# A change to a kernel

A Trainium2 kernel in Tile. Each change is traced through the code before it is run; then its result is given, and at the end why.

## The inputs

From the reference program:

~~~python
D_MODEL = 1024
BATCH = 1
SEQ = 512
DEPTH = 2
N_A_LAYERS = DEPTH // 2
N_B_LAYERS = DEPTH - N_A_LAYERS
HEAD_DIM = 64
MIX_WIDTH = D_MODEL
MEM_HEADS = 4
MEM_WIDTH = MEM_HEADS * HEAD_DIM
N_MEM = 256
LRU_WIDTH = MIX_WIDTH - MEM_WIDTH
LRU_BLOCKS = 6
LRU_BLOCK = LRU_WIDTH // LRU_BLOCKS
CONV_WIDTH = 4
LRU_C = 8.0
SWA_Q_HEADS = (MIX_WIDTH - MEM_WIDTH) // HEAD_DIM
SWA_KV_HEADS = 4
SWA_GROUP = SWA_Q_HEADS // SWA_KV_HEADS
KV_WIDTH = SWA_KV_HEADS * HEAD_DIM
WINDOW = 128
BLOCK = 128
ROPE_DIM = HEAD_DIM // 4
ROPE_THETA = 500000.0
D_FF = -(-8 * D_MODEL // (3 * 256)) * 256
A_IN_WIDTH = 2 * LRU_WIDTH + MEM_WIDTH
B_IN_WIDTH = SWA_Q_HEADS * HEAD_DIM + MEM_WIDTH
EPS = 1e-6
NEG_INF = -1e30
DEPTH_2 = 1
GRID_W = 64
CTX_LEN = 256
D_MIX = D_MODEL
D_MLSTM = D_MIX // 2
MLSTM_HEADS = 4
MLSTM_DH = D_MLSTM // MLSTM_HEADS
QKV_BLOCK = 4
N_QKV_BLOCKS = D_MLSTM // QKV_BLOCK
CONV_K = 3
CHUNK = 128
D_FOURIER = D_MIX - D_MLSTM
FOURIER_GROUPS = 4
N_EXPERT_GROUPS = 4
def setup_inputs(seed=0):
    out = dict(first_inputs(seed))
    for name, value in second_inputs(seed + 1).items():
        if name != "x":
            out[name + "_2"] = value
    return out
def setup_inputs(seed=0):
    import zlib
    import numpy as np
    out = dict(_drawn_inputs(seed))
    spreads = {}
    factors = {'b_gate_r': 4.741,
     'b_gate_i': 3.34,
     'sinks': 3.397,
     'ctx_2': 2.859,
     'b_ada_2': 3.359,
     'g_pre_mix_2': 3.141,
     'g_post_mix_2': 3.848,
     'g_post_ffn_2': 8.0,
     'conv_b_2': 4.97,
     'mlstm_norm_w_2': 7.524,
     'mlstm_skip_2': 8.0,
     'b_router_group_2': 4.276,
     'b_router_expert_2': 8.0}
    for name, (base, spread) in spreads.items():
        noise = np.random.default_rng([zlib.crc32(name.encode()), seed]).standard_normal(out[name].shape)
        drawn = base * np.exp(spread * noise) if base else spread * noise
        out[name] = jnp.asarray(drawn.astype(out[name].dtype))
    for name, factor in factors.items():
        out[name] = (out[name] * factor).astype(out[name].dtype)
    return out
~~~

## The kernel

This version passes the check below. Parts that the changes do not touch are left out, as marked.

~~~python
import math
import numpy as np
import concourse.bass as bass
import concourse.tile as tile
from concourse import mybir
F32 = mybir.dt.float32
F32R = mybir.dt.float32r
I32 = mybir.dt.int32
AF = mybir.ActivationFunctionType
ALU = mybir.AluOpType
AX = mybir.AxisListType
PSUM = bass.MemoryType.PSUM
DRAM = bass.MemoryType.DRAM
P = 128
T = 512
D = 1024
NM = 256
DFF = 2816
EPS = 1e-6
NEG = -1e30
FFN_PARTS = [(0, 8), (8, 7), (15, 7)]
HEAD_ORDER = [0, 3, 1, 4, 2, 5, 6, 9, 7, 10, 8, 11]
Q_PERM = np.concatenate([np.arange(h * 64, h * 64 + 64) for h in HEAD_ORDER])
def _cols(v):
    return np.ascontiguousarray(v.reshape(-1, P).T)
def _feat(x):
    n = x.shape[0]
    return np.ascontiguousarray(x.T.reshape(-1, P, n).transpose(1, 0, 2))
def _wchunks(w, width=256):
    k, m = w.shape
    return np.ascontiguousarray(w.reshape(k // P, P, m // width, width).transpose(2, 1, 0, 3))
VEC = {}
CST = {}
CS1 = {}
CS2 = {}
NE = 16
ORDER_F = [0, 1, 2, 3, 4, 5]
ORDER_B = [1, 0, 5, 4, 3, 2]
def _pack(parts, table):
    at = 0
    out = []
    for name, a in parts:
        table[name] = (at, a.shape[1])
        at += a.shape[1]
        out.append(a)
    return np.ascontiguousarray(np.concatenate(out, 1))
def _consts():
# ... lines 48 to 52 left out
    C = np.ones((P, T), f)
    S = np.zeros((P, T), f)
# ... lines 55 to 77 left out
    def blk(x):
        return x.reshape(4, P, T).transpose(1, 0, 2).reshape(P, 4 * T).astype(f)
# ... lines 80 to 92 left out
def _consts3():
    f = np.float32
    m = np.arange(P)
    lt = (m[:, None] < m[None, :]).astype(f)
    io = np.broadcast_to(np.arange(4, dtype=f), (P, 4))
    eb = np.broadcast_to((np.arange(NE) * T).astype(f), (P, NE))
    return np.ascontiguousarray(np.concatenate([lt, io, eb], 1))
def _sincos():
    f = np.float32
    q = D // 4
    freq = (f(1.0) / (f(10000.0) ** (np.arange(q, dtype=f) / f(q)))).astype(f)
    rows, cols = T // 64, 64
    r = np.arange(rows, dtype=f)[:, None] * freq
    c = np.arange(cols, dtype=f)[:, None] * freq
    er = np.concatenate([np.sin(r), np.cos(r)], -1)
    ec = np.concatenate([np.sin(c), np.cos(c)], -1)
    emb = np.concatenate([np.broadcast_to(er[:, None], (rows, cols, D // 2)),
                          np.broadcast_to(ec[None], (rows, cols, D // 2))], -1)
    return emb.reshape(T, D).astype(f)
def _bdiag(w):
    out = np.zeros((4, P, P), w.dtype)
    w = w.reshape(4, 32, 4, 4)
    for b in range(32):
        out[:, 4 * b:4 * b + 4, 4 * b:4 * b + 4] = w[:, b]
    return np.ascontiguousarray(out.transpose(1, 0, 2))
def prep(i):
# ... lines 119 to 188 left out
    a["b_rt"] = np.ascontiguousarray(np.concatenate([i["b_router_group_2"][0], i["b_router_expert_2"][0]])[None])
    g = i["w_gate_2"][0].reshape(NE, 8, P, T)
    u = i["w_up_2"][0].reshape(NE, 8, P, T)
    a["w_gu"] = np.ascontiguousarray(np.concatenate([g, u], 3).transpose(0, 2, 1, 3))
    a["w_dn"] = np.ascontiguousarray(i["w_down_2"][0].reshape(NE, 4, P, D).transpose(0, 2, 1, 3))
    tab = D + np.arange(NE * T, dtype=np.int32)
    a["tab0"] = np.ascontiguousarray(tab.reshape(NE * T, 1))
    a["dest"] = np.ascontiguousarray(
        (np.arange(T, dtype=np.int32).reshape(4, P).T[:, :, None] * 2 + np.arange(2, dtype=np.int32)).reshape(P, 8))
    return a
class Kern:
    def __init__(self, tc, I, O, tap=None):
        self.tc, self.nc, self.I, self.O = tc, tc.nc, I, O
        self.tapf = tap
        self.fake = None
    def tap(self, name, ap):
        if self.tapf and name in self.O:
            self.nc.sync.dma_start(self.O[name], ap)
    def v(self, name):
        s, n = VEC[name]
        return self.vec[:, s:s + n]
    def c(self, name):
        if name in CST:
            s, n = CST[name]
            return self.cst[:, s:s + n]
        s, n = CS1[name]
        return self.cst1[:, s:s + n]
    def X1(self, shape, dt=F32):
        return self.px.tile([P, *shape], dt, name="X1")
    def split(self, hi, lo, src, scale=None):
        nc = self.nc
        if scale is None:
            nc.scalar.copy(hi, src)
            nc.vector.tensor_sub(lo, src, hi.bitcast(F32))
        else:
            nc.scalar.activation(hi, src, AF.Copy, scale=scale)
            nc.vector.scalar_tensor_tensor(lo, src, scale, hi.bitcast(F32), op0=ALU.mult, op1=ALU.subtract)
    def mm3(self, ps, wh, wl, xh, xl, start, stop):
        mm = self.nc.tensor.matmul
        mm(ps, lhsT=wh, rhs=xh, start=start, stop=False)
        mm(ps, lhsT=wh, rhs=xl, start=False, stop=False)
        mm(ps, lhsT=wl, rhs=xh, start=False, stop=stop)
    def wload(self, src, K, gain=None):
        nc = self.nc
        raw = self.pw.tile([P, K, 256], F32, name="wraw", bufs=self.rawb)
        nc.sync.dma_start(raw, src)
        out = []
        for k0 in range(0, K, 4):
            n = min(4, K - k0)
            hi = self.pw.tile([P, 4, 256], F32R, name="whi", bufs=self.wbufs)
            lo = self.pw.tile([P, 4, 256], F32R, name="wlo", bufs=self.wbufs)
            if gain is None:
                self.split(hi[:, :n], lo[:, :n], raw[:, k0:k0 + n])
            else:
                for k in range(n):
                    self.split(hi[:, k], lo[:, k], raw[:, k0 + k], gain[:, k0 + k:k0 + k + 1])
            out.append((hi, lo))
        return out
    def dense(self, chunks, K, xh, xl, N, evac, first=4, gain=None, order=None):
        M = len(chunks) * 2
# ... lines 249 to 252 left out
        while i < M:
# ... lines 254 to 257 left out
            for m in grp:
                if m // 2 not in loaded:
                    loaded[m // 2] = self.wload(chunks[m // 2], K, gain)
                ps.append(self.pps.tile([P, T], F32, name="mm", bufs=6))
            for k in range(K):
                for m, p in zip(grp, ps):
                    hi, lo = loaded[m // 2][k // 4]
                    o = (m % 2) * P
                    self.mm3(p[:, :N], hi[:, k % 4, o:o + P], lo[:, k % 4, o:o + P], xh[:, k, :N], xl[:, k, :N],
                             k == 0, k == K - 1)
            for m, p in zip(grp, ps):
                evac(m, p[:, :N])
    def rsqrt(self, y, x, w):
        nc = self.nc
        t = self.pt.tile([P, w], I32, name="rs_t", bufs=2)
        a = self.pt.tile([P, w], F32, name="rs_a", bufs=2)
        nc.vector.tensor_scalar(t, x.bitcast(I32), 1, None, op0=ALU.logical_shift_right)
        nc.vector.tensor_scalar(y.bitcast(I32), t, -1.0, 1597463007.0, op0=ALU.mult, op1=ALU.add)
        for _ in range(3):
            nc.vector.tensor_mul(a, y, y)
            nc.vector.scalar_tensor_tensor(a, a, -0.5, x, op0=ALU.mult, op1=ALU.mult)
            nc.vector.scalar_tensor_tensor(y, a, 1.5, y, op0=ALU.add, op1=ALU.mult)
    def rstd_row(self, accs, N, out, dim=D):
        nc = self.nc
        nt = N // P
        ps = self.pps.tile([P, T], F32, name="ax", bufs=2)
# ... lines 284 to 287 left out
        x = self.pt.tile([P, 4], F32, name="rs_x", bufs=2)
        y = self.pt.tile([P, 4], F32, name="rs_y", bufs=2)
        nc.vector.tensor_scalar(x[:, :nt], ps[:, :nt], 1.0 / dim, EPS, op0=ALU.mult, op1=ALU.add)
        self.rsqrt(y[:, :nt], x[:, :nt], nt)
        dg = self.pt.tile([P, 4, P], F32, name="tmp", bufs=self.tb)
        nc.vector.tensor_mul(dg[:, :nt], self.c("ident")[:, None, :].to_broadcast([P, nt, P]),
                             y[:, :nt, None].to_broadcast([P, nt, P]))
        ps2 = self.pps.tile([P, T], F32, name="ax", bufs=2)
        nc.tensor.matmul(ps2[:, :N], lhsT=self.ones, rhs=dg[:, :nt].rearrange("p a b -> p (a b)"), start=True, stop=True)
        nc.scalar.copy(out, ps2[:, :N])
    def tmp(self, n=T):
        t = self.pt.tile([P, T], F32, name="tmp", bufs=self.tb)
        return t[:, :n]
    def sq_acc(self, acc, src, first):
        nc = self.nc
        if first:
            nc.scalar.activation(acc, src, AF.Square)
        else:
            s = self.tmp(acc.shape[-1])
            nc.scalar.activation(s, src, AF.Square)
            nc.gpsimd.tensor_add(acc, acc, s)
    def acc_tile(self, n=T):
        t = self.pt.tile([P, T], F32, name="acc", bufs=2)
        return t[:, :n]
    def row_tile(self, n=T):
        t = self.pt.tile([P, T], F32, name="rrow", bufs=2)
        return t[:, :n]
    def post_norm(self, mix, acc, gain, h, next_gain, last=None):
# ... lines 316 to 319 left out
        if last is None:
            xh = self.p1.tile([P, 8, T], F32R, name="xh")
            xl = self.p1.tile([P, 8, T], F32R, name="xl")
        acc2 = self.acc_tile() if last is None else last
        for c in range(8):
            t = self.tmp()
            nc.vector.scalar_tensor_tensor(t, mix[:, c], gain[:, c:c + 1], rr, op0=ALU.mult, op1=ALU.mult)
            (nc.gpsimd if c % 2 else nc.vector).tensor_add(h[:, c], h[:, c], t)
            if last is None:
                self.split(xh[:, c], xl[:, c], h[:, c], None if next_gain is None else next_gain[:, c:c + 1])
            self.sq_acc(acc2, h[:, c], c == 0)
        if last is not None:
            return acc2
        rr2 = self.row_tile()
        self.rstd_row([acc2], T, rr2)
        return xh, xl, rr2
    def out_proj(self, chunks, yh, yl):
        mix = self.X1([8, T])
        acc = self.acc_tile()
        def evac(m, ps):
            self.sq_acc(acc, ps, m == 0)
            self.nc.vector.tensor_copy(mix[:, m], ps)
        self.dense(chunks, 8, yh, yl, T, evac)
        return mix, acc
    def ffn(self, l, xh, xl, rr):
# ... lines 345 to 348 left out
        for p, (s, n) in enumerate(FFN_PARTS):
            ah = self.p1.tile([P, 8, T], F32R, name="ah")
            al = self.p1.tile([P, 8, T], F32R, name="al")
            gt = {}
            def evac(m, ps):
                j = m // 2
                t = self.tmp()
                if m % 2 == 0:
                    nc.vector.tensor_mul(t, ps, rr)
                    nc.scalar.activation(t, t, AF.Silu)
                    gt[j] = t
                else:
                    nc.vector.tensor_mul(t, ps, rr)
                    (nc.gpsimd if j % 2 else nc.vector).tensor_mul(t, t, gt.pop(j))
                    self.split(ah[:, j], al[:, j], t)
            self.dense([self.I[f"w_fi{l}"][s + j] for j in range(n)], 8, xh, xl, T, evac, first=first)
            for _ in range(4):
# ... lines 366 to 368 left out
            def evac2(m, ps):
                if p == 0:
                    nc.vector.tensor_copy(mix[:, m], ps)
                else:
                    nc.vector.tensor_add(mix[:, m], mix[:, m], ps)
                if last:
                    self.sq_acc(acc, mix[:, m], m == 0)
            self.dense([self.I[f"w_fo{l}_{p}"][j] for j in range(4)], n, ah, al, T, evac2, first=2)
        return mix, acc
    def mem_kv(self):
# ... lines 379 to 381 left out
        mh = self.p1.tile([P, 8, NM], F32R, name="ah")
        ml = self.p1.tile([P, 8, NM], F32R, name="al")
# ... lines 384 to 390 left out
        for l in range(2):
            mk = self.p1.tile([P, 2, NM], F32, name=f"mk{l}")
            mv = self.p1.tile([P, 2, 256], F32, name=f"mv{l}")
            self.mk.append(mk)
            self.mv.append(mv)
            def evac(m, ps):
                if m < 2:
                    nc.vector.tensor_mul(mk[:, m], ps, rr)
                    return
                t = self.tmp(NM)
                nc.vector.tensor_mul(t, ps, rr)
                pt = self.pps.tile([P, T], F32, name="ax", bufs=2)
                for b in range(2):
                    nc.tensor.transpose(pt[:, b * P:(b + 1) * P], t[:, b * P:(b + 1) * P], self.c("ident"))
                nc.scalar.copy(mv[:, :, (m - 2) * P:(m - 1) * P], pt[:, :256].rearrange("p (b f) -> p b f", b=2))
            self.dense([self.I[f"w_mem{l}"][j] for j in range(2)], 8, mh, ml, NM, evac)
    def pv_evac(self, pls, yh, yl, c):
        for r, ps in enumerate(pls):
            s = slice(64 * r, 64 * r + 64)
            self.nc.scalar.copy(yh[s, c], ps[s])
            self.nc.vector.tensor_sub(yl[s, c], ps[s], yh[s, c].bitcast(F32))
    def mem_attn(self, l, mq, yh, yl):
        nc = self.nc
        mk, mv = self.mk[l], self.mv[l]
        for c in range(2):
            pts = [self.p1.tile([P, 2, T], F32, name="pT", bufs=2) for _ in range(2)]
            for tp in range(2):
                pss = [self.pps.tile([P, 2, NM], F32, name="mm", bufs=6) for _ in range(2)]
# ... lines 419 to 423 left out
                for r in range(2):
                    ps = pss[r]
                    st = self.pt.tile([P, 3, 2], F32, name="at_s", bufs=3)
                    nc.vector.reduce_max(st[:, 0], ps, axis=AX.X)
                    nc.vector.tensor_scalar(st[:, 0], st[:, 0], -0.125, None, op0=ALU.mult)
                    e = self.pt.tile([P, 2, NM], F32, name="tmp", bufs=self.tb)
# ... lines 430 to 433 left out
                    px = self.pps.tile([P, 2, 2, P], F32, name="ax", bufs=2)
# ... lines 435 to 440 left out
            for r in range(2):
                ps = self.pps.tile([P, T], F32, name="mm", bufs=6)
# ... lines 443 to 446 left out
    def log_sigmoid_cols(self, out, x, n):
        nc = self.nc
        t = self.p1.tile([P, 4, n], F32, name="ls")
# ... lines 450 to 462 left out
    def layer_a(self, h):
        nc = self.nc
        I = self.I
        xh = self.p1.tile([P, 8, T], F32R, name="xh")
        xl = self.p1.tile([P, 8, T], F32R, name="xl")
# ... lines 468 to 474 left out
        kv = self.p1.tile([P, 4, T], F32, name="kv")
        wg = kv[:, :3].rearrange("p a (b c) -> p (a b) c", b=4).rearrange("p (a j) c -> p a j c", j=2)
        nc.sync.dma_start(wg, I["w_gate"])
        lam = self.p1.tile([P, 3, 6], F32, name="lam")
# ... lines 479 to 481 left out
        hb = self.p1.tile([P, 2, 6], F32, name="hb")
# ... lines 483 to 486 left out
        sc = self.p1.tile([P, 8, T], F32, name="ah")
        av, vv, zv = {}, {}, {}
        mq = hs[:, 6:8]
        def lru1(c):
# ... lines 491 to 498 left out
            pr = [self.pps.tile([P, T], F32, name="ax", bufs=2) for _ in range(2)]
# ... lines 500 to 513 left out
        def lru2(c):
            z, v, a = zv[c], vv[c], av[c]
            nc.scalar.activation(z, z, AF.Sqrt)
            nc.vector.memset(z[:, 0:1], 1.0)
            nc.vector.scalar_tensor_tensor(v, v, 0.5, z, op0=ALU.mult, op1=ALU.mult)
            nc.vector.tensor_tensor_scan(hs[:, c], a, v, 0.0, op0=ALU.mult, op1=ALU.add)
        xrs = {}
        st = {}
        def evac(m, ps):
# ... lines 523 to 530 left out
            elif m < 8:
                nc.vector.tensor_mul(mq[:, m - 6], ps, rr)
                if m == 7:
                    st["yh"] = self.p1.tile([P, 8, T], F32R, name="ah")
                    st["yl"] = self.p1.tile([P, 8, T], F32R, name="al")
# ... lines 536 to 552 left out
    def rope(self, out, src):
        nc = self.nc
        ps = self.pps.tile([P, T], F32, name="ax", bufs=2)
        nc.tensor.matmul(ps, lhsT=self.c("perm"), rhs=src, start=True, stop=True)
        t = self.tmp()
        nc.vector.tensor_mul(t, ps, self.c("ropes"))
        nc.gpsimd.tensor_mul(out, src, self.c("ropec"))
        nc.gpsimd.tensor_add(out, out, t)
    def layer_b(self, h, xh, xl, rr, acc2):
        nc = self.nc
        I = self.I
        kv = self.p1.tile([P, 4, T], F32, name="kv")
        kT = kv[:, :2]
        vt = kv[:, 2:].rearrange("p a (b c) -> p (a b) c", b=2)
        sk = self.p1.tile([P, 12], F32, name="sk")
        nc.sync.dma_start(sk, I["sinks"].to_broadcast([P, 12]))
        def evac_kv(m, ps):
            t = self.tmp()
            nc.vector.tensor_mul(t, ps, rr)
            if m < 2:
                self.rope(kT[:, m], t)
                return
            pt = self.pps.tile([P, 4, P], F32, name="ax", bufs=2)
            for b in range(4):
                nc.tensor.transpose(pt[:, b], t[:, b * P:(b + 1) * P], self.c("ident"))
            nc.scalar.copy(vt[:, :, (m - 2) * P:(m - 1) * P], pt)
        self.dense([I["w_kv"][j] for j in range(2)], 8, xh, xl, T, evac_kv, gain=self.v("norm_kv"))
        qm = self.X1([8, T])
        yh = self.p1.tile([P, 8, T], F32R, name="ah")
        yl = self.p1.tile([P, 8, T], F32R, name="al")
        def swa(c):
            kc = c // 3
            pls = [self.pps.tile([P, T], F32, name="mm", bufs=6) for _ in range(2)]
            skc = sk[:, 2 * c:2 * c + 2]
            for np_ in range(2):
                pss = [self.pps.tile([P, 2, 256], F32, name="mm", bufs=6) for _ in range(2)]
# ... lines 589 to 595 left out
                for r in range(2):
                    ps = pss[r]
                    e = self.pt.tile([P, 2, 256], F32, name="tmp", bufs=self.tb)
                    st = self.pt.tile([P, 5, 2], F32, name="sw_s", bufs=3)
# ... lines 600 to 614 left out
                    px = self.pps.tile([P, 2, 2, P], F32, name="ax", bufs=2)
                    pT = self.pt.tile([P, 2, 2, P], F32, name="tmp", bufs=self.tb)
# ... lines 617 to 633 left out
        def evac_q(m, ps):
            if m >= 6:
                nc.vector.tensor_mul(qm[:, m], ps, rr)
                if m == 7:
                    self.mem_attn(1, qm[:, 6:8], yh, yl)
                return
            t = self.tmp()
            nc.vector.tensor_mul(t, ps, rr)
            self.rope(qm[:, m], t)
            swa(m)
# ... lines 644 to 649 left out
        for f in range(2):
            po = self.p1.tile([P, 4, T], F32, name="kv")
# ... lines 652 to 656 left out
    def c2(self, name):
        s, n = CS2[name]
        return self.cst2[:, s:s + n]
    def ada_start(self):
        nc = self.nc
        self.sc = self.pt.tile([P, 2, 8], F32, name="silc")
        for j, n in enumerate(("c", "c_ctx")):
            nc.scalar.activation(self.sc[:, j], self.v(n), AF.Silu)
        self.ada_next = 0
    def ada_step(self):
# ... lines 667 to 671 left out
        raw = self.pw.tile([P, 8, 256], F32, name="wraw", bufs=self.rawb)
        nc.sync.dma_start(raw, self.I["w_ada"][j])
        for w in range(2 if j < 8 else 1):
# ... lines 675 to 681 left out
            ps = self.pps.tile([P, T], F32, name="ax", bufs=2)
# ... lines 683 to 687 left out
            else:
                r, o = divmod((j - 8) * 256, D)
                ro = self.pt.tile([1, 3, 256], F32, name="rowt", bufs=1)
# ... lines 691 to 699 left out
    def conv3(self, out, x, n, st):
        nc = self.nc
        for c in range(4):
            y = self.tmp(n)
            nc.scalar.activation(y, x[:, c], AF.Identity, bias=self.v("conv_b_2")[:, c:c + 1],
                                 scale=self.v("conv2_w1")[:, c:c + 1])
            nc.vector.scalar_tensor_tensor(y[:, 1:], x[:, c, :n - 1], self.v("conv2_w0")[:, c:c + 1], y[:, 1:],
                                           op0=ALU.mult, op1=ALU.add)
            nc.vector.scalar_tensor_tensor(y[:, :n - 1], x[:, c, 1:], self.v("conv2_w2")[:, c:c + 1], y[:, :n - 1],
                                           op0=ALU.mult, op1=ALU.add)
            nc.scalar.activation(out[:, c], y, AF.Silu)
    def features(self, xm, act, n, q, k, v, G, c0):
        nc = self.nc
        for w, (src, dst) in enumerate(((act, q), (act, k), (xm, v))):
            for c in range(4):
                ps = self.pps.tile([P, T], F32, name="mm", bufs=6)
                nc.tensor.matmul(ps[:, :n], lhsT=self.wqkv[:, w, c], rhs=src[:, c], start=True, stop=True)
                nc.scalar.copy(dst[:, c], ps[:, :n])
        ps = self.pps.tile([P, T], F32, name="ax", bufs=2)
        for w, src in enumerate((q, k, v)):
# ... lines 720 to 726 left out
        for t in range(n // P):
            for src, dst in ((k, self.ktok), (v, self.vext)):
                px = self.pps.tile([P, 4, P], F32, name="mm", bufs=6)
# ... lines 730 to 732 left out
    def mix_in(self, h, acc):
        nc, tc, I = self.nc, self.tc, self.I
        gs = self.pm.tile([P, 2, 8], F32, name="gs")
        for w in range(2):
            nc.vector.scalar_tensor_tensor(gs[:, w], self.modc[:, w, 8:16], 1.0, self.v("g_pre_mix_2"),
                                           op0=ALU.add, op1=ALU.mult)
        def modulate(dh, dl, src, w, n, rr):
            for c in range(8):
                t = self.tmp(n)
                sh = self.modc[:, w, c:c + 1]
                nc.vector.scalar_tensor_tensor(t, src[:, c], gs[:, w, c:c + 1], rr, op0=ALU.mult, op1=ALU.mult)
                nc.scalar.activation(dh[:, c], t, AF.Identity, bias=sh)
                nc.vector.scalar_tensor_tensor(dl[:, c], t, sh, dh[:, c].bitcast(F32), op0=ALU.add, op1=ALU.subtract)
        with tc.tile_pool(name="pa", bufs=1) as pa, tc.tile_pool(name="pw2", bufs=1) as pw:
            self.pw = pw
            self.wqkv = pa.tile([P, 3, 4, P], F32, name="wqkv")
            nc.sync.dma_start(self.wqkv, I["w_qkv"])
            self.wif = pa.tile([P, 12, P], F32, name="wif")
            nc.sync.dma_start(self.wif, I["w_if"])
            wfo = self.pt.tile([P, 4, P], F32, name="tmp", bufs=self.tb)
            nc.sync.dma_start(wfo, I["w_four"])
            dftc = pa.tile([P, 2, P], F32, name="dftc")
            nc.sync.dma_start(dftc, I["dftc"])
            ab = pa.tile([P, 4, 2, P], F32, name="ab")
            for j in range(2):
                ps = self.pps.tile([P, 4, P], F32, name="mm", bufs=6)
                nc.tensor.matmul(ps, lhsT=dftc[:, j], rhs=wfo, start=True, stop=True)
                nc.scalar.copy(ab[:, :, j], ps)
            NC = 256
# ... lines 762 to 764 left out
            qkv = self.pm.tile([P, 3, 4, NC], F32, name="X2")
            c3 = self.pm.tile([P, 2, 8, NC], F32R, name="X3")
# ... lines 767 to 780 left out
            xl = self.pm.tile([P, 8, T], F32R, name="X2")
            modulate(xh, xl, h, 0, T, rr)
            xu = self.pm.tile([P, 2, 4, T], F32, name="X4")
            xm, u = xu[:, 0], xu[:, 1]
            def evac(m, ps):
                if m < 4:
                    nc.vector.tensor_copy(xm[:, m], ps)
                    if m == 3:
                        self.conv3(self.act, xm, T, None)
                elif m < 8:
                    nc.scalar.activation(self.sz[:, m - 4], ps, AF.Silu)
                else:
                    nc.vector.tensor_copy(u[:, m - 8], ps)
            self.dense([I["w_in2"][j] for j in range(6)], 8, xh, xl, T, evac)
            qk = self.pm.tile([P, 2, 4, T], F32, name="X2")
# ... lines 796 to 799 left out
            for t in range(4):
                for g in range(0, 4, 2):
                    ps = self.pps.tile([P, 2, 256], F32, name="mm", bufs=6)
# ... lines 803 to 806 left out
    def gate_rows(self, pb):
        nc = self.nc
        W = 768
        ig, f = self.G
        a01 = pb.tile([64, W], F32, name="gM")
        nc.sync.dma_start(a01, self.I["a01"][0:64])
        b = pb.tile([64, W], F32, name="gb")
        t = pb.tile([64, W], F32, name="gt")
        t1 = pb.tile([P, W], F32, name="gT1")
        t2 = pb.tile([P, W], F32, name="gT2")
        sm = pb.tile([64, 4, 6], F32, name="gsm")
# ... lines 818 to 824 left out
        M = pb.tile([64, W], F32, name="gM")
# ... lines 826 to 828 left out
        F, B = slice(0, 32), slice(32, 64)
# ... lines 830 to 853 left out
        dg = pb.tile([64, 8, 6], F32, name="gdg")
        nc.vector.tensor_mul(dg, self.c2("rowsel")[0:64, :, None].to_broadcast([64, 8, 6]),
                             dc[:, None, :].to_broadcast([64, 8, 6]))
        ps = self.pps.tile([P, T], F32, name="ax", bufs=2)
        nc.tensor.matmul(ps[:, :48], lhsT=self.ones[0:64], rhs=dg.rearrange("p a b -> p (a b)"), start=True, stop=True)
        self.decay = self.pk.tile([P, 8, 6], F32, name="decay")
        nc.vector.tensor_copy(self.decay, ps[:, :48].rearrange("p (a b) -> p a b", b=6))
        self.colt = self.pk.tile([P, 6, 2, P], F32, name="colt")
        for ch in range(6):
            px = self.pps.tile([P, 2, P], F32, name="ax", bufs=2)
# ... lines 864 to 866 left out
        self.mh = self.pk.tile([64, T], F32R, name="mh")
        self.ml = self.pk.tile([64, T], F32R, name="mlo")
# ... lines 869 to 871 left out
        self.selr = self.pk.tile([64, 8, P], F32R, name="selr")
        for j in range(2):
            ss = self.pt.tile([P, 4, P], F32, name="tmp", bufs=self.tb)
            nc.sync.dma_start(ss[0:64], self.I["sel"][0:64, 4 * j:4 * j + 4])
            nc.scalar.copy(self.selr[:, 4 * j:4 * j + 4], ss[0:64])
    def col(self, ch, kind, d, h):
        r = 64 * (kind % 2) + 32 * d + h
        return self.colt[:, ch, kind // 2, r:r + 1]
    def mlstm(self, pb):
        nc = self.nc
        scale = P ** -0.5
        for h in range(4):
            hout = pb.tile([P, 4, P], F32, name="hout", bufs=2)
            s_ps = self.pps.tile([P, 4, P], F32, name="mm", bufs=6)
# ... lines 886 to 888 left out
            s_sb = pb.tile([P, 4, P], F32, name="ssb", bufs=2)
            nc.scalar.activation(s_sb, s_ps, AF.Copy, scale=scale)
            for d in range(2):
                r = 4 * d + h
                order = (ORDER_F, ORDER_B)[d]
                kw = pb.tile([P, 5, P], F32, name="kw", bufs=2)
                C = pb.tile([P, 5, 132], F32, name="C", bufs=2)
                for j in range(5):
                    ch = order[j]
                    nc.vector.tensor_scalar(kw[:, j], self.ktok[:, ch, h], self.col(ch, 1, d, h), None, op0=ALU.mult)
                    cps = self.pps.tile([P, T], F32, name="mm", bufs=6)
# ... lines 900 to 906 left out
                mps = self.pps.tile([P, 4, P], F32, name="ax", bufs=2)
                nc.tensor.matmul(mps, lhsT=self.selr[:, r], rhs=self.mh, start=True, stop=False)
                nc.tensor.matmul(mps, lhsT=self.selr[:, r], rhs=self.ml, start=False, stop=True)
                dd = pb.tile([P, 4, P], F32, name="dd", bufs=2)
# ... lines 911 to 916 left out
                for ch in range(4):
                    pos = order.index(2 + ch) - 1
                    p1 = self.pps.tile([P, 2, 256], F32, name="mm", bufs=6)
# ... lines 920 to 922 left out
                    nm = pb.tile([P, 132], F32, name="nm", bufs=3)
# ... lines 924 to 935 left out
            mv = pb.tile([P, 4, 2], F32, name="lnmv", bufs=2)
            rs = pb.tile([P, 4], F32, name="lnr", bufs=2)
            for ch in range(4):
                bs = pb.tile([P, 6], F32, name="lnbs", bufs=2)
                nc.vector.bn_stats(bs, hout[:, ch])
                nc.vector.bn_aggr(mv[:, ch], bs)
            va = pb.tile([P, 4], F32, name="lnva", bufs=2)
            nc.vector.tensor_scalar(va, mv[:, :, 1], EPS, None, op0=ALU.add)
            self.rsqrt(rs, va, 4)
            hps = self.pps.tile([P, T], F32, name="ax", bufs=2)
# ... lines 946 to 954 left out
    def fourier(self):
        nc = self.nc
        ct = self.c2("ct").rearrange("p (a b) -> p a b", b=T)
        st = self.c2("st").rearrange("p (a b) -> p a b", b=T)
        for g in range(4):
            ps = self.pps.tile([P, T], F32, name="mm", bufs=6)
            for t in range(4):
                for j, m in enumerate((ct, st)):
                    nc.tensor.matmul(ps, lhsT=self.pq[:, t, g, j * P:(j + 1) * P], rhs=m[:, t], start=t + j == 0,
                                     stop=t + j == 4)
            self.split(self.yh[:, 4 + g], self.yl[:, 4 + g], ps)
    def row_bcast(self, out, r):
        self.nc.sync.dma_start(out, self.modr[r:r + 1].to_broadcast([P, D]))
    def cols_rstd(self, out, ssq, n=4):
        nc = self.nc
        x = self.pt.tile([P, 4], F32, name="rs_x", bufs=2)
        nc.vector.tensor_scalar(x, ssq, 1.0 / D, EPS, op0=ALU.mult, op1=ALU.add)
        self.rsqrt(out, x, 4)
    def mix_out(self, h):
        nc, tc, I = self.nc, self.tc, self.I
        with tc.tile_pool(name="pc", bufs=1) as pc:
            rows = pc.tile([P, 3, D], F32, name="rows")
# ... lines 977 to 979 left out
            for t in range(4):
                for f in range(2):
                    px = self.pps.tile([P, 4, P], F32, name="mm", bufs=6)
# ... lines 983 to 985 left out
            y = self.pm.tile([P, 4, D], F32, name="X2")
            ssq = pc.tile([P, 3, 4], F32, name="ssq")
            for f in range(2):
                ps = [self.pps.tile([P, T], F32, name="mm", bufs=6) for _ in range(4)]
                for kk in range(2):
                    raw = pc.tile([P, 4, T], F32, name="wraw2", bufs=2)
                    nc.sync.dma_start(raw, I["w_out2"][f, kk])
                    for k in range(4):
                        hi = pc.tile([P, T], F32R, name="whi2", bufs=6)
                        lo = pc.tile([P, T], F32R, name="wlo2", bufs=6)
# ... lines 996 to 1005 left out
            rs = pc.tile([P, 2, 4], F32, name="rs")
# ... lines 1007 to 1013 left out
            hT = pc.tile([P, 8, T], F32, name="hT")
            for t in range(4):
# ... lines 1016 to 1019 left out
                for f in range(2):
                    px = self.pps.tile([P, 4, P], F32, name="mm", bufs=6)
                    for c in range(4):
                        o = (4 * f + c) * P
                        nc.tensor.transpose(px[:, c], y[:, t, o:o + P], self.c("ident"))
                    nc.scalar.copy(hT[:, 4 * f:4 * f + 4, t * P:(t + 1) * P], px)
            self.tap("h2", y)
            wr = pc.tile([P, 8, 20], F32, name="wr")
            nc.sync.dma_start(wr, I["w_rt"])
            br = pc.tile([P, 20], F32, name="br")
            nc.sync.dma_start(br, I["b_rt"].to_broadcast([P, 20]))
            lps = self.pps.tile([P, 4, 20], F32, name="ax", bufs=2)
# ... lines 1032 to 1034 left out
            lg = pc.tile([P, 4, 20], F32, name="lg")
            nc.vector.tensor_add(lg, lps, br[:, None].to_broadcast([P, 4, 20]))
            self.route(pc, lg)
    def route(self, pc, lg):
        nc = self.nc
        g, e = lg[:, :, 0:4], lg[:, :, 4:20].rearrange("p t (g j) -> p t g j", j=4)
        c3 = pc.tile([P, P + 20], F32, name="c3")
        nc.sync.dma_start(c3, self.I["cst3"])
        lt, io, eb = c3[:, :P], c3[:, P:P + 4], c3[:, P + 4:]
        dest = self.pm2.tile([P, 8], I32, name="dest")
# ... lines 1045 to 1047 left out
        def t4(*sh):
            n[0] += 1
            return pc.tile([P, *sh], F32, name=f"rt{n[0]}")
        def b4(x):
            return x[:, :, None].to_broadcast([P, 4, 4])
        def first_max(x):
            mx, oh, ix = t4(4), t4(4, 4), t4(4)
            nc.vector.reduce_max(mx, x, axis=AX.X)
            nc.vector.tensor_tensor(oh, x, b4(mx), op=ALU.is_equal)
            nc.vector.scalar_tensor_tensor(oh, oh, -100.0, io_b, op0=ALU.mult, op1=ALU.add)
            nc.vector.tensor_reduce(ix, oh, axis=AX.X, op=ALU.min)
            nc.vector.tensor_tensor(oh, oh, b4(ix), op=ALU.is_equal)
            return mx, oh
# ... lines 1061 to 1081 left out
        A = [t4(4, 16), t4(4, 16)]
# ... lines 1083 to 1087 left out
        AA = t4(4, 16)
        nc.vector.tensor_add(AA, A[0], A[1])
        rp = self.pps.tile([P, 5, 16], F32, name="ax", bufs=2)
        for t in range(4):
            for u in range(t):
                nc.tensor.matmul(rp[:, t], lhsT=self.ones, rhs=AA[:, u], start=u == 0, stop=False)
            nc.tensor.matmul(rp[:, t], lhsT=lt, rhs=AA[:, t], start=t == 0, stop=True)
        for t in range(4):
            nc.tensor.matmul(rp[:, 4], lhsT=self.ones, rhs=AA[:, t], start=t == 0, stop=t == 3)
# ... lines 1097 to 1099 left out
        pos, posi = t4(4, 2), self.pm2.tile([P, 4, 2], I32, name="posi")
# ... lines 1101 to 1114 left out
        ti = pc.tile([64, P], I32, name="ti")
        nc.sync.dma_start(ti, self.tab.rearrange("(r s) o -> r (s o)", s=P))
        tf = pc.tile([64, P], F32, name="tf")
        nc.vector.tensor_copy(tf, ti)
        tp = self.pps.tile([P, 64], F32, name="ax", bufs=2)
# ... lines 1120 to 1123 left out
    def moe(self, O):
        nc, tc, I = self.nc, self.tc, self.I
        with tc.tile_pool(name="pe", bufs=1) as pe:
            cnts = [nc.values_load(self.cnt[0:1, e:e + 1], min_val=0, max_val=T) for e in range(NE)]
            def gather(i):
                xg = pe.tile([P, D], F32, name="xg", bufs=2)
                nc.gpsimd.indirect_dma_start(out=xg, out_offset=None, in_=self.h2d[:],
                                             in_offset=bass.IndirectOffsetOnAxis(ap=self.srci[:, i:i + 1], axis=0))
                return xg
            def scatter(i, yo):
                nc.gpsimd.indirect_dma_start(out=self.yd[:],
                                             out_offset=bass.IndirectOffsetOnAxis(ap=self.dsti[:, i:i + 1], axis=0),
                                             in_=yo, in_offset=None)
            def transposed(src, n, split):
                out = []
                for f in range(n // 4):
                    px = self.pps.tile([P, 4, P], F32, name="ax", bufs=2)
                    for c in range(4):
                        o = (4 * f + c) * P
                        nc.tensor.transpose(px[:, c], src[:, o:o + P], self.c("ident"))
                    hi = pe.tile([P, 4, P], F32R if split else F32, name="tph" if split else "tpf", bufs=5 if split else 3)
                    if split:
                        lo = pe.tile([P, 4, P], F32R, name="tpl", bufs=5)
                        self.split(hi, lo, px)
                        out.append((hi, lo))
                    else:
                        nc.scalar.copy(hi, px)
                        out.append((hi, None))
                return out
            def block(i, xt, gu, dn, fast, between=None):
                ps = [self.pps.tile([P, T], F32, name="mm", bufs=6) for _ in range(2)]
                for k in range(8):
                    hi, lo = xt[k // 4]
                    w = gu(k)
                    for j in range(2):
                        s = slice(j * T, (j + 1) * T)
                        if fast:
                            self.mm3(ps[j], hi[:, k % 4], lo[:, k % 4], w[0][:, s], w[1][:, s], k == 0, k == 7)
                        else:
                            nc.tensor.matmul(ps[j], lhsT=hi[:, k % 4], rhs=w[:, s], start=k == 0, stop=k == 7)
                a = pe.tile([P, T], F32, name="a", bufs=2)
                nc.scalar.activation(a, ps[0], AF.Silu)
                nc.vector.tensor_mul(a, a, ps[1])
                if between:
                    between()
                (at,) = transposed(a, 4, fast)
                yo = pe.tile([P, D], F32, name="yo", bufs=2)
                ps = [self.pps.tile([P, T], F32, name="mm", bufs=6) for _ in range(2)]
                for k in range(4):
                    w = dn(k)
                    for j in range(2):
                        s = slice(j * T, (j + 1) * T)
                        if fast:
                            self.mm3(ps[j], at[0][:, k], at[1][:, k], w[0][:, s], w[1][:, s], k == 0, k == 3)
                        else:
                            nc.tensor.matmul(ps[j], lhsT=at[0][:, k], rhs=w[:, s], start=k == 0, stop=k == 3)
                nc.scalar.copy(yo[:, :T], ps[0])
                nc.vector.tensor_copy(yo[:, T:], ps[1])
                scatter(i, yo)
            raws, cache, xts = {}, {}, {}
            def loads(e):
                rg = pe.tile([P, 8, D], F32, name="rg", bufs=2)
                rd = pe.tile([P, 4, D], F32, name="rd", bufs=2)
                for k in range(0, 8, 2):
                    nc.sync.dma_start(rg[:, k:k + 2], I["w_gu"][e][:, k:k + 2])
                for k in range(0, 4, 2):
                    nc.sync.dma_start(rd[:, k:k + 2], I["w_dn"][e][:, k:k + 2])
                raws[e] = (rg, rd)
            def piece(e, which, k):
                if (e, which, k) not in cache:
                    hi = pe.tile([P, D], F32R, name="ehi", bufs=4)
                    lo = pe.tile([P, D], F32R, name="elo", bufs=4)
                    self.split(hi, lo, raws[e][which][:, k])
                    cache[e, which, k] = (hi, lo)
                return cache[e, which, k]
            def rest(e, b):
                with tc.If(cnts[e] > b * P):
                    rg, rd = raws[e]
                    xt = transposed(gather(4 * e + b), 8, False)
                    block(4 * e + b, xt, lambda k: rg[:, k], lambda k: rd[:, k], False)
                    if b < 3:
                        rest(e, b + 1)
            loads(0)
            xts[0] = transposed(gather(0), 8, True)
            for e in range(NE):
                nxt = e + 1 < NE
                if nxt:
                    loads(e + 1)
                    xg = gather(4 * (e + 1))
                def between():
                    if nxt:
                        xts[e + 1] = transposed(xg, 8, True)
                block(4 * e, xts[e], lambda k: piece(e, 0, k), lambda k: piece(e, 1, k), True, between)
                if nxt:
                    for k in range(2):
                        piece(e + 1, 0, k)
                rest(e, 1)
        with tc.tile_pool(name="pf", bufs=1) as pf:
            row = pf.tile([P, D], F32, name="row")
            self.row_bcast(row, 3)
            ssq = pf.tile([P, 4], F32, name="ssq")
            rs = pf.tile([P, 4], F32, name="rs")
            ys = []
            for t in range(4):
                yi = pf.tile([P, 2, D], F32, name="yi", bufs=4)
# ... lines 1229 to 1240 left out
    def second(self, h, acc):
        nc, tc, I = self.nc, self.tc, self.I
        with tc.tile_pool(name="pq", bufs=1) as pq:
            self.pq_ = pq
            self.G = [pq.tile([64, 768], F32, name=f"G{j}") for j in range(2)]
            self.ktok = pq.tile([P, 6, 4, P], F32, name="ktok")
            self.vext = pq.tile([P, 6, 4, 129], F32, name="vext")
            nc.vector.memset(self.vext[:, :, :, P:P + 1], 1.0)
            self.act = pq.tile([P, 4, T], F32, name="act")
            self.sz = pq.tile([P, 4, T], F32, name="sz")
# ... lines 1251 to 1257 left out
            self.yh = self.pm.tile([P, 8, T], F32R, name="X3")
            self.yl = self.pm.tile([P, 8, T], F32R, name="X4")
            n2 = sum(n for _, n in CS2.values())
            with tc.tile_pool(name="pk", bufs=1) as pk:
                self.pk = pk
                self.cst2 = pk.tile([P, n2], F32, name="cst2")
                nc.sync.dma_start(self.cst2, I["cst2"])
                with tc.tile_pool(name="pg", bufs=1) as pg:
                    self.gate_rows(pg)
                with tc.tile_pool(name="pb", bufs=1) as pb:
                    self.wis = pb.tile([P, 4, 8], F32, name="wis")
# ... lines 1269 to 1279 left out
    def run(self):
# ... lines 1281 to 1284 left out
        with tc.tile_pool(name="p0", bufs=1) as p0, tc.tile_pool(name="pm2", bufs=1) as pm2, \
                tc.tile_pool(name="px", bufs=1) as px, \
                tc.tile_pool(name="pd", bufs=1, space=DRAM) as pd, \
                tc.tile_pool(name="pps", bufs=1, space=PSUM) as pps:
# ... lines 1289 to 1291 left out
            self.vec = p0.tile([P, nv], F32, name="vec")
            nc.sync.dma_start(self.vec, self.I["vec"])
            self.ones = p0.tile([P, P], F32, name="ones")
            nc.vector.memset(self.ones, 1.0)
            self.cst = p0.tile([P, ncst], F32, name="cst")
            self.modc = p0.tile([P, 2, 16], F32, name="modc")
            acc2 = p0.tile([P, T], F32, name="acc2")
            self.wk = pm2.tile([P, 2, 4], F32, name="wk")
            self.cnt = pm2.tile([1, 16], I32, name="cnt")
            self.dsti = pm2.tile([P, 64], I32, name="dsti")
            self.srci = pm2.tile([P, 64], I32, name="srci")
            self.tab = pd.tile([NE * T, 1], I32, name="tab")
            self.h2d = pd.tile([T, D], F32, name="h2d")
            self.yd = pd.tile([D + NE * T, D], F32, name="yd")
            self.modr = pd.tile([4, D], F32, name="modr")
            with tc.tile_pool(name="ph", bufs=1) as ph:
                h = ph.tile([P, 8, T], F32, name="h")
                with tc.tile_pool(name="pt1", bufs=1) as pt, tc.tile_pool(name="p1", bufs=1) as p1, \
                        tc.tile_pool(name="pw", bufs=1) as pw:
                    self.pt, self.p1, self.pw = pt, p1, pw
                    if self.fake is None:
# ... lines 1313 to 1317 left out
                        self.cst1 = p1.tile([P, n1], F32, name="cst1")
# ... lines 1319 to 1323 left out
                        self.tap("hB2", h)
                    else:
                        nc.sync.dma_start(h, self.I["fake"])
                        nc.sync.dma_start(self.cst, self.I["cst"])
# ... lines 1328 to 1339 left out
                with tc.tile_pool(name="pt2", bufs=1) as pt, tc.tile_pool(name="pm", bufs=1) as pm:
                    self.pt, self.pm = pt, pm
                    self.second(h, acc)
            with tc.tile_pool(name="pt3", bufs=1) as pt:
                self.pt = pt
                self.moe(self.O["out"])
def kernel(**inputs):
    import concourse.bacc as bacc
    from concourse.bass_utils import run_bass_kernel_spmd
    arrays = prep({k: np.asarray(v) for k, v in inputs.items()})
    nc = bacc.Bacc("TRN2", target_bir_lowering=False, num_devices=1)
    I = {k: nc.dram_tensor(k + "_in", a.shape, mybir.dt.from_np(a.dtype), kind="ExternalInput").ap()
         for k, a in arrays.items()}
    out = nc.dram_tensor("out_0", (T, D), F32, kind="ExternalOutput").ap()
    with tile.TileContext(nc) as tc:
        Kern(tc, I, {"out": out}).run()
    r = run_bass_kernel_spmd(nc, [{k + "_in": a for k, a in arrays.items()}], core_ids=[0])
    return r.results[0]["out_0"].reshape(1, T, D)
~~~

## The check

Each version is built for the chip and then run in the instruction-level simulator with its race detector on. The run must end, and the outputs must be finite and agree with the reference within bounds. A version can fail by a data race, a semaphore race, a deadlock, NaN or inf, wrong values, a read of memory that it has not written, or a refusal by the build. The simulator fills memory that was never written with NaN and refuses most reads of bytes that still belong to an earlier tile. Tile gives a tile its slot at its first write; tiles of one tag take their slots in the order in which the code first writes them, while other ready work may be reordered; a deadlock over slots is found when the kernel is built.

## Change 1, to the kernel above

~~~diff
--- before.py
+++ after.py
@@ -1167,7 +1167,7 @@
                 if between:
                     between()
                 (at,) = transposed(a, 4, fast)
-                yo = pe.tile([P, D], F32, name="yo", bufs=2)
+                yo = pe.tile([P, D], F32, name="yo", bufs=3)
                 ps = [self.pps.tile([P, T], F32, name="mm", bufs=6) for _ in range(2)]
                 for k in range(4):
                     w = dn(k)
@@ -1179,7 +1179,7 @@
                             nc.tensor.matmul(ps[j], lhsT=at[0][:, k], rhs=w[:, s], start=k == 0, stop=k == 3)
                 nc.scalar.copy(yo[:, :T], ps[0])
                 nc.vector.tensor_copy(yo[:, T:], ps[1])
-                scatter(i, yo)
+                return yo
             raws, cache, xts = {}, {}, {}
             def loads(e):
                 rg = pe.tile([P, 8, D], F32, name="rg", bufs=2)
@@ -1200,24 +1200,28 @@
                 with tc.If(cnts[e] > b * P):
                     rg, rd = raws[e]
                     xt = transposed(gather(4 * e + b), 8, False)
-                    block(4 * e + b, xt, lambda k: rg[:, k], lambda k: rd[:, k], False)
+                    scatter(4 * e + b, block(4 * e + b, xt, lambda k: rg[:, k], lambda k: rd[:, k], False))
                     if b < 3:
                         rest(e, b + 1)
+            xgs = {0: gather(0)}
             loads(0)
-            xts[0] = transposed(gather(0), 8, True)
+            xts[0] = transposed(xgs[0], 8, True)
             for e in range(NE):
                 nxt = e + 1 < NE
                 if nxt:
+                    xgs[e + 1] = gather(4 * (e + 1))
                     loads(e + 1)
-                    xg = gather(4 * (e + 1))
+                if e:
+                    scatter(4 * (e - 1), yo)
                 def between():
                     if nxt:
-                        xts[e + 1] = transposed(xg, 8, True)
-                block(4 * e, xts[e], lambda k: piece(e, 0, k), lambda k: piece(e, 1, k), True, between)
+                        xts[e + 1] = transposed(xgs[e + 1], 8, True)
+                yo = block(4 * e, xts[e], lambda k: piece(e, 0, k), lambda k: piece(e, 1, k), True, between)
                 if nxt:
                     for k in range(2):
                         piece(e + 1, 0, k)
                 rest(e, 1)
+            scatter(4 * (NE - 1), yo)
         with tc.tile_pool(name="pf", bufs=1) as pf:
             row = pf.tile([P, D], F32, name="row")
             self.row_bcast(row, 3)
~~~

### Trace

1. The hunks in order.
- `yo` in `block` goes from `bufs=2` to `bufs=3`. Tag "yo" in pool `pe` holds [128, 1024] F32, 4096 bytes a partition.
- The end of `block`: `scatter(i, yo)` becomes `return yo`.
- `rest`: `scatter(4 * e + b, block(...))`, which is inside the `tc.If`.
- Prologue: `xgs = {0: gather(0)}` is issued before `loads(0)`. `transposed` reads `xgs[0]`.
- Loop head: `xgs[e + 1] = gather(4 * (e + 1))` comes before `loads(e + 1)`. Then `if e: scatter(4 * (e - 1), yo)`.
- `between` reads `xgs[e + 1]`, and the loop binds `yo = block(...)`.
- After the loop: `scatter(4 * (NE - 1), yo)`, still inside the `with` of `pe`.

2. Space. Pool `pe` per partition:
- xg 2×4096 = 8192
- tph 5×2048 = 10240
- tpl 10240
- tpf 3×2048 = 6144
- a 2×2048 = 4096
- yo 3×4096 = 12288
- rg 2×32768 = 65536
- rd 2×16384 = 32768
- ehi 16384
- elo 16384

The sum is 182272. Pool `px` stays open and holds X1, 8×512×4 = 16384, which gives 198656. The Trainium skill's SBUF page leaves about 208 KiB after the descriptor scratch, so about 14,200 bytes remain. Of these, `ones` takes 512, `acc2` 2048, `modc` 128, and `wk`, `cnt`, `dsti`, `srci`, `dest`, `posi` well under 1 KiB together. About 10.5 KiB is left for `vec`, `cst` and pool `pt3`. The widths of `vec` and `cst` are set in left-out lines. Pool `ph` (h), pools `pt1`, `p1`, `pw` and pools `pt2`, `pm` are closed before `moe`. The rotary and permutation tables can be in `cst1`, which belongs to the closed `p1`. The total cannot be formed exactly; nothing printed exceeds the limit.

3. Which rows does each scatter address?
- e=0: no scatter at the head; `yo` becomes the result of block 0.
- e=1: `scatter(0, yo)` runs before `yo` is rebound, so column 0 of `dsti` goes with block 0.
- e=7: `scatter(24, yo)` takes the tile of block 24, bound at e=6.
- e=15: `scatter(56, yo)` with block 56. After the loop, `scatter(60, yo)` with block 60.

Every primary block is scattered once, each with its own index. `yo` inside `block` and in `scatter`'s parameters is local, and `rest` does not rebind the outer `yo`, because it passes the return value directly. The indices close.

4. Are both halves of `yo` written before each scatter? `nc.scalar.copy(yo[:, :T], ps[0])` and `nc.vector.tensor_copy(yo[:, T:], ps[1])` fill all 1024 columns before `return yo`. The scatter traced later reads that same tile, so Tile records the read after both writers. In `rest`, the call evaluates `block` first and the scatter second, in the same If body. No read of unwritten bytes arises.

5. Can the longer life of `yo` exhaust its slots? Worst trip, e=0 with all three conditionals traced: Y0 (block 0) is live until `scatter(0, yo)` at the head of e=1, which follows `rest(0, 1)` in program order.
- Inside the If: Y1 is first written, then scattered.
- The nested If: Y2, then its scatter.
- The innermost: Y3, then its scatter.

If slots were handed out strictly by turn, Y3 would need Y0's slot, whose release lies after the If, and that would be a cycle. Tile, however, allocates slots from a free pool, with a release depending on the accessors of that tile. Y0 takes slot 0, Y1 slot 1, Y2 slot 2. Y3 takes slot 1 once Y1's scatter, earlier in the same branch, has finished. Two slots serve the nested chain beside the pinned one.

6. At the head of e=1: the scatter of Y0 frees slot 0, and block 4 writes a new `yo`. Even if that write is placed before the scatter, a slot of the finished conditional tiles is free. For e=7 the state is the same: one pinned tile, at most two others. At e=15, `rest(15, 1)` runs with block 60's tile pinned, then the final scatter releases it. No instruction needed by a scatter waits on a later `yo`. Closed by the free-pool allocation.

7. The xg slots (2). Order: g0, g4, then rest gathers of expert 0, then g8, and so on. g0 is read by `xts[0]` before block 0. g4 is read by `between()` inside block 0, before `rest(0, 1)`. At its first gather both earlier xg tiles have had all their reads traced ahead, so each can be released. At e=7, g32 is read in block 28, before `rest(7, 1)`. At e=15 `nxt` is false and neither a loop-head gather nor a missing key is touched. `between` reads `e` in the same trip that defines it. Entries kept in the dict hold no slot, since release depends on accesses.

8. Does moving the gather ahead of `loads` form a cycle? `loads(e + 1)` writes rg and rd, whose older tiles belong to expert e-1, last read in `rest(e - 1, 1)`, already traced. The gather uses only xg, `srci` and `h2d`. No crossing dependency. The tph count is unchanged: two for `xts[e]`, two for `xts[e + 1]`, one for `at`, five. PSUM tags mm and ax keep their writers, sizes and order.

9. DRAM order. A scatter into `self.yd[:]` now follows the conditional scatters of its own expert. The skill's DMA page says two DMAs on one queue are not ordered in completion, so queue position cannot be used. Both scatters name the whole `yd` tile, so Tile records write after write and supplies the waits. Their index columns also differ: `scatter(4*(e-1))` uses another column than 4(e-1)+1..3. How the entries are filled is in left-out lines of `route`, and the diff leaves them alone. The gathers read `h2d`, not `yd`.

10. End of the loop. The last scatter is issued before `pe` closes, so its SBUF read is traced before pool `pf` reuses the bytes. The reads of `yd` into `yi` lie in left-out lines after it, and the scatter is a tracked write to that tile. `dsti` is in `pm2`, still open. The indirect DMA remains on `nc.gpsimd` with SBUF operands and a DRAM target, the same operands as before, legal for that engine.

11. Weighing. No fault was found. The riskiest new access is the deferred `scatter(4 * (e - 1), yo)`, whose tile must survive up to three nested blocks sharing its tag. It is closed by `bufs=3` with free-pool slots and the scatters inside `rest`. The remaining doubts are the unseen `cst` and `vec` widths and slot accounting inside nested conditionals. The forecast is that the version passes.

Verdict before the run: it passes the check (chance of passing: 83 in 100).

### Result

The version deadlocked.

~~~text
DeadlockException: Deadlock detected!
Tile ehi_11883 (needed by I-11885, InstTensorCopy from kernel.py::221) is waiting for a slot of tag 'ehi' (without tag= or offset=, a tile's tag is its name) of pool 'pe' (bufs=4); all of that tag's slots are held by ehi_11637, ehi_11641, ehi_11863, ehi_11873.
Tile yo_11692 (needed by I-11645, BassTileConditionalBlock from kernel.py::1200) is waiting for a slot of tag 'yo' (without tag= or offset=, a tile's tag is its name) of pool 'pe' (bufs=3); only 1 of that tag's slots is held (by yo_11592), but this control-flow block can't start until as many are free as its body uses.
Tile rg_11838 (needed by I-11840, InstDMACopy from kernel.py::1188) is waiting for a slot of tag 'rg' (without tag= or offset=, a tile's tag is its name) of pool 'pe' (bufs=2); all of that tag's slots are held by rg_11442, rg_11472.
Tile rd_11839 (needed by I-11844, InstDMACopy from kernel.py::1190) is waiting for a slot of tag 'rd' (without tag= or offset=, a tile's tag is its name) of pool 'pe' (bufs=2); all of that tag's slots are held by rd_11443, rd_11473.
If the tiles on a line above must be live at the same time, raise bufs= for their tag or give some of them another tag.
  line 1358, in kernel: with tile.TileContext(nc) as tc:
~~~

## Trying a fix

The yo line says that the conditional block from line 1200, `tc.If` in `rest`, cannot start: of 3 slots of tag "yo" only one is held, by yo_11592, yet the body needs more than the 2 left. Its three nested blocks write three yo tiles. yo_11592 is a primary block's result, and moving its `scatter` behind `rest(e, 1)` set the fault off: the conditional scatters also write `self.yd`, so the deferred one is ordered after the If, which waits for its slot. The ehi, rg and rd lines are later work queued behind that If. A repair must keep the pinned tile out of the slots that the body claims. A tag of its own for conditional results does so within the same three slots, whereas a fourth slot would cost 4096 bytes.

~~~diff
--- before.py
+++ after.py
@@ -1168,5 +1168,5 @@
                     between()
                 (at,) = transposed(a, 4, fast)
-                yo = pe.tile([P, D], F32, name="yo", bufs=3)
+                yo = pe.tile([P, D], F32, name="yo" if fast else "yr", bufs=2 if fast else 1)
                 ps = [self.pps.tile([P, T], F32, name="mm", bufs=6) for _ in range(2)]
                 for k in range(4):
~~~

The If now asks only for the one slot of "yr", and each of its tiles is released by a scatter in the same branch before the next is written. A pinned primary tile uses "yo", which no conditional touches, and at most two live there. Space stays at three slots of 4096 bytes, 182272 in `pe`. Remaining risks are the space total with the unseen `vec` and `cst`, and a second cycle hidden by this one; both look small. Chance of passing: 88 in 100.

The patched version passed the check.

The run confirms that the deadlock is gone once conditional results have a tag of their own; the patched version was not run on a chip. It does not test the four-slot alternative that the cause names. It does show that the block can start with the one slot of "yr", although its three bodies write three tiles of that tag. The patch cures the fault for the check and keeps the deferred scatter. In return, each nested `yr` write waits for the preceding block's scatter.

## Why change 1 failed

The deciding rule is in the message: a control-flow block "can't start until as many are free as its body uses". It is a count taken at entry, before any scatter inside can free a slot.

Before the change, `scatter(i, yo)` ended `block`, so no primary tile was pinned across the conditional. Two slots passed there although the nest makes three `yo` tiles, so a block's need is not always one slot per tile.

On a chip. The build stops while the instructions are being ordered, so no program exists and nothing reaches a chip.

The trace in hindsight. Step 5 raised the right cycle and then dismissed it: "Two slots serve the nested chain beside the pinned one." It assumed that the conditional's tiles take slots one at a time, and never checked this against the entry of the `tc.If`, which is scheduled as one discrete unit. Three bodies in `rest`, one pinned `yo` and `bufs=3` were all printed; with one slot counted for each body at entry, 3 + 1 exceeds 3.

Step 6 is also false: "No instruction needed by a scatter waits on a later `yo`." The conditional itself waits on its body's tiles. Its "a slot of the finished conditional tiles is free" presumes a conditional that never starts. Step 9 noted that Tile records write after write on `yd`, which puts the deferred scatter behind the conditional, but never joined this to step 5. Step 8 compared only the moved gather with `loads`; it did not ask what stalls behind the conditional. Step 11 repeated the error with "closed by `bufs=3` with free-pool slots". The 182272-byte sum in step 2 recounts correctly, and the patched version leaves it unchanged.

To carry over. When a tile's last use moves from before a Tile conditional to after it, and a dependency, here the one on `yd`, keeps it behind the block, add the tile held across the block to the slots of its tag that the nested body uses, and compare the sum with `bufs`. Do not count on scatters inside the block to free slots for its entry.
